# A change to a kernel

A Trainium2 kernel in Tile. Each change is traced through the code before it is run; then its result is given, and at the end why.

## The inputs

From the reference program:

~~~python
D_MODEL = 1024
BATCH = 1
SEQ = 512
DEPTH = 2
GRID_W = 64
CTX_LEN = 256
HEAD_DIM = 64
D_MIX = D_MODEL
RWKV_WIDTH = D_MIX // 4
RWKV_HEADS = RWKV_WIDTH // HEAD_DIM
RWKV_LORA_W = 64
RWKV_LORA_A = 64
RWKV_LORA_G = 128
RWKV_IN = 3 * RWKV_WIDTH + RWKV_LORA_W + RWKV_LORA_A + RWKV_LORA_G
RWKV_SPLITS = (RWKV_WIDTH, 2 * RWKV_WIDTH, 3 * RWKV_WIDTH, 3 * RWKV_WIDTH + RWKV_LORA_W, 3 * RWKV_WIDTH + RWKV_LORA_W + RWKV_LORA_A)
CONV_W = 3
GN_EPS = 64e-5
S5_WIDTH = D_MIX // 4
S5_CH = 16
S5_GROUPS = S5_WIDTH // S5_CH
S5_STATE = 64
ATT_WIDTH = D_MIX - RWKV_WIDTH - S5_WIDTH
ATT_HEADS = ATT_WIDTH // HEAD_DIM
ATT_KV_HEADS = 2
ATT_GQ = ATT_HEADS // ATT_KV_HEADS
WINDOW = 128
ATT_BLOCK = 128
ROPE_BASE = 10000.0
IN_SPLITS = (RWKV_IN, RWKV_IN + S5_WIDTH, RWKV_IN + S5_WIDTH + ATT_WIDTH, RWKV_IN + S5_WIDTH + ATT_WIDTH + ATT_KV_HEADS * HEAD_DIM)
D_IN = IN_SPLITS[-1] + ATT_KV_HEADS * HEAD_DIM
N_GROUPS = 4
EXPERTS_PER_GROUP = 8
TOP_K_EXPERT = 2
N_MOD = 6
~~~

The reference program's inputs, by name, type and shape:

~~~text
x: float32 [1, 512, 1024]
c: float32 [1, 1024]
ctx: float32 [1, 256, 1024]
c_ctx: float32 [1024]
w_mod: float32 [2, 1024, 6144]
b_mod: float32 [2, 6144]
w_in: float32 [2, 1024, 2048]
rwkv_conv: float32 [2, 3, 1024]
rwkv_w0: float32 [2, 2, 256]
rwkv_w2: float32 [2, 2, 64, 256]
rwkv_a0: float32 [2, 2, 256]
rwkv_a2: float32 [2, 2, 64, 256]
rwkv_g2: float32 [2, 128, 256]
rwkv_k_k: float32 [2, 256]
rwkv_k_a: float32 [2, 256]
rwkv_r_k: float32 [2, 4, 64]
rwkv_gn_w: float32 [2, 256]
rwkv_gn_b: float32 [2, 256]
s5_lam_re: float32 [2, 2, 16, 64]
s5_lam_im: float32 [2, 2, 16, 64]
s5_log_dt: float32 [2, 2, 16]
s5_b_re: float32 [2, 16, 64, 16]
s5_b_im: float32 [2, 16, 64, 16]
s5_c_re: float32 [2, 16, 16, 64]
s5_c_im: float32 [2, 16, 16, 64]
s5_d: float32 [2, 256]
s5_glu_w: float32 [2, 256, 256]
s5_glu_b: float32 [2, 256]
attn_sink: float32 [2, 8]
w_out: float32 [2, 1024, 1024]
ln1_g: float32 [2, 1024]
ln1_b: float32 [2, 1024]
ln2_g: float32 [2, 1024]
ln2_b: float32 [2, 1024]
router_group_w: float32 [2, 1024, 4]
router_group_b: float32 [2, 4]
router_expert_w: float32 [2, 1024, 32]
router_expert_b: float32 [2, 32]
expert_w_gate: float32 [2, 32, 1024, 512]
expert_w_up: float32 [2, 32, 1024, 512]
expert_w_down: float32 [2, 32, 512, 1024]
~~~

## The kernel

This version passes the check below. Parts that the changes do not touch are left out, as marked.

~~~python
import itertools
import math
from contextlib import ExitStack
import numpy as np
import concourse.bass as bass
import concourse.tile as tile
from concourse import mybir
from concourse.masks import make_identity
F32 = mybir.dt.float32
BF = mybir.dt.bfloat16
I32 = mybir.dt.int32
F32R = mybir.dt.float32r
# ... lines 13 to 17 left out
D = 1024
CT, LT = 256, 512
T = CT + LT
# ... lines 21 to 25 left out
class K:
    def __init__(self, tc, a):
        self.tc, self.nc, self.a = tc, tc.nc, a
        self.dr = {}
        self.stream = ('m', 8)
    def dram(self, name, shape, dt=F32):
        if name not in self.dr:
            self.dr[name] = self.nc.dram_tensor(name, shape, dt).ap()
        return self.dr[name]
    def bank(self):
        return self.ps.tile([128, 512], F32, name='b_' + self.stream[0], tag='b_' + self.stream[0], bufs=self.stream[1])
    def pool(self, name, st, **kw):
        return st.enter_context(self.tc.tile_pool(name=name, bufs=1, **kw))
# ... lines 39 to 42 left out
def row(ap):
    return ap.rearrange("(o n) -> o n", o=1)
# ... lines 45 to 62 left out
def mod_c(k):
    nc = k.nc
    cc = k.cp.tile([128, 8, 32], F32, name='cc')
    nc.vector.memset(cc, 0.0)
    t = k.cp.tile([128, 2, 8], F32, name='ct')
# ... lines 68 to 71 left out
    pm = k.cp.tile([128, 4, 32], F32, name='pm')
    nc.gpsimd.iota(pm, pattern=[[-32, 4], [-1, 32]], base=0, channel_multiplier=1, allow_small_or_imprecise_dtypes=True)
    nc.vector.tensor_scalar(pm, pm, 0.0, None, op0=ALU.is_equal)
    k.sel = k.cp.tile([128, 2], F32, name='sel')
    nc.vector.tensor_reduce(k.sel, pm[:, :, 0:2].rearrange("p g s -> p s g"), axis=AX.X, op=ALU.add)
    k.cols = []
    for l in range(2):
        bc = k.cp.tile([128, 16], F32, name='bmc%d' % l)
        nc.scalar.dma_start(bc, k.a['b_mod'][l, 0:2048].rearrange("(j p) -> p j", p=128))
        k.cols.append((k.cp.tile([128, 2, 8, 2], F32, name='cols%d' % l), bc))
def mod_unit(k, l, mp, c0, n, bufs=2):
# ... lines 83 to 86 left out
    p, p2 = b[:, 0:n], b[:, n:]
    for kk in range(8):
        g = kk % 4
        nc.tensor.matmul(p[32 * g:32 * g + 32, :], k.cc[:, kk, :], wt[:, kk, :], start=kk < 4, stop=kk >= 4, tile_position=(0, 32 * g))
    r = mp.tile([128, n], F32, name='mres', bufs=bufs)
    nc.scalar.copy(r, p)
    v = c0 // 1024
    if n == 512:
        p2 = k.bank()
    if v < 2:
        cols, bc = k.cols[l]
        j0, m = c0 // 128, n // 128
        for j in range(m):
            nc.tensor.matmul(p2[:, 2 * j:2 * j + 2], r[:, 128 * j:128 * j + 128], k.sel, start=True, stop=True)
        nc.vector.scalar_tensor_tensor(cols[:, v, j0 % 8:j0 % 8 + m, :], p2[:, 0:2 * m].rearrange("p (j s) -> p j s", s=2), float(v),
                                       bc[:, j0:j0 + m, None].to_broadcast([128, m, 2]), op0=ALU.add, op1=ALU.add)
        return
    nc.tensor.matmul(p2[0:2, 0:n], k.sel, r, start=True, stop=True)
    b = mp.tile([2, n], F32, name='bmr', bufs=bufs)
    nc.scalar.dma_start(b, row(k.a['b_mod'][l, c0:c0 + n]).to_broadcast([2, n]))
    o = mp.tile([2, n], F32, name='mrow', bufs=bufs)
    nc.vector.scalar_tensor_tensor(o, p2[0:2, 0:n], 1.0 if v == 4 else 0.0, b, op0=ALU.add, op1=ALU.add)
    nc.scalar.dma_start(k.dram('modrow%d' % l, [2, 4, 1024])[:, v - 2, c0 % 1024:c0 % 1024 + n], o)
def x_tile(k, l, xT, i, x):
# ... lines 111 to 113 left out
    for h in range(2):
# ... lines 115 to 117 left out
        for j in range(4):
# ... lines 119 to 122 left out
            else:
                nc.scalar.activation(o, p[:, 128 * j:128 * j + 128], AF.Identity, bias=cols[:, 0, kk, q:q + 1], scale=cols[:, 1, kk, q:q + 1])
def proj(k, l, pp, xT, sink, tiles):
# ... lines 126 to 128 left out
    wt, at = None, None
    for m in tiles:
        if at != m // 4:
            at = m // 4
            if (l, at) in k.win:
                wt = k.win[l, at]
            else:
                wt = k.win[l, at] = pp.tile([128, 8, 512], F32, name='win', bufs=2)
                nc.sync.dma_start(wt, w[:, :, at * 512:at * 512 + 512])
# ... lines 138 to 145 left out
def rwkv_consts(k):
    nc, c = k.nc, k.cp
    k.cum, k.msk = [], []
    for d in range(2):
# ... lines 150 to 155 left out
        s = c.tile([128, 2, 64], F32, name='msk%d' % d)
        st = ALU.is_gt if d == 0 else ALU.is_lt
        for h in range(2):
            r = slice(64 * h, 64 * h + 64)
            nc.vector.tensor_scalar(s[r, 0, :], k.jp[r, r], 0.0, None, op0=st)
            nc.vector.tensor_scalar(s[r, 1, :], k.jp[r, r], 0.0, None, op0=op)
        k.msk.append(s)
    k.blk = c.tile([128, 2], F32, name='blk')
    nc.vector.memset(k.blk, 0.0)
    for h in range(2):
        nc.vector.memset(k.blk[64 * h:64 * h + 64, h:h + 1], -EM05)
    k.hpm = c.tile([128, 2], F32, name='hpm')
    nc.vector.memset(k.hpm, 0.0)
    for h in range(2):
# ... lines 170 to 189 stand in the diff
    for j in range(3):
        k.nc.scalar.dma_start(cv[:, :, j], k.a['rwkv_conv'][l, j].rearrange("(m p) -> p m", p=128))
    return cv
def conv_sink(k, P, cv, cvd, m, s, p, n):
    nc = k.nc
    c0 = SEGS[s][0]
    o = P.tile([128, 512], F32, name='cvs', bufs=3)
    nc.scalar.activation(o[:, :n], p[:, :n], AF.Copy, scale=cv[:, m, 1:2])
    nc.vector.scalar_tensor_tensor(o[:, 1:n], p[:, 0:n - 1], cv[:, m, 0:1], o[:, 1:n], op0=ALU.mult, op1=ALU.add)
    nc.vector.scalar_tensor_tensor(o[:, 0:n - 1], p[:, 1:n], cv[:, m, 2:3], o[:, 0:n - 1], op0=ALU.mult, op1=ALU.add)
    to_tiles(k, cvd, m, c0, n, o)
# ... lines 201 to 229 stand in the diff
        if out:
            GL[i] = P.tile([128, 128], F32, name='gl%d' % i)
            A.activation(GL[i], Cv[:, 7, :], AF.Tanh, scale=0.5)
# ... lines 233 to 247 stand in the diff
        o = slice(128 * m0, 512)
        A.copy(rk[:, o], p[:, o])
        r, kt = rk[:, 0:256], rk[:, 256:512]
        p = k.bank()
        for m in range(2):
            tr(k, p[:, m * 128:m * 128 + 128], Cv[:, 4 + m, :])
        VT[i] = P.tile([128, 256], F32, name='vt%d' % i)
        A.copy(VT[i], p[:, 0:256])
        kk = Q.tile([128, 256], F32, name='kk', bufs=2)
        sq = Q.tile([128, 256], F32, name='sq', bufs=1)
        G.tensor_tensor(kk, kt, pb['k_k'], op=ALU.mult)
        G.tensor_tensor(sq, kk, kk, op=ALU.mult)
        ss = Q.tile([128, 4], F32, name='ss', bufs=2)
        V.tensor_reduce(ss, sq.rearrange("p (h n) -> p h n", h=4), axis=AX.X, op=ALU.add)
# ... lines 262 to 265 left out
        for d in range(2):
            nc.tensor.matmul(c[:, 256 * d:256 * d + 256], k.cum[d], sg[:, 256 * d:256 * d + 256], start=True, stop=True)
        pg = k.bank()
        for d in range(2):
            for q in range(2):
                j = d * 2 + q
                nc.tensor.matmul(pg[:, 2 * j:2 * j + 2], sg[:, 256 * d + 128 * q:256 * d + 128 * q + 128], k.blk, start=True, stop=True)
        gc = P.tile([128, 8], F32, name='gc%d' % i)
        A.activation(gc, pg[:, 0:8], AF.Exp)
# ... lines 275 to 292 stand in the diff
            ks = Q.tile([128, 256], F32, name='ks', tag='sq', bufs=1)
            G.tensor_tensor(ks, kd[:, 0], kd[:, 1], op=ALU.add)
            G.tensor_tensor(ks, ks, pb['r_k'], op=ALU.mult)
            G.tensor_tensor(ks, ks, r, op=ALU.mult)
            bon[i] = P.tile([128, 4], F32, name='b4_%d' % i)
            V.tensor_reduce(bon[i], ks.rearrange("p (h n) -> p h n", h=4), axis=AX.X, op=ALU.add)
            V.tensor_tensor(rh, rh, r[:, None, :].to_broadcast([128, 2, 256]), op=ALU.mult)
        kh, bt = kd, av
# ... lines 301 to 352 stand in the diff
        G.memset(Bm, 0.0)
# ... lines 354 to 361 stand in the diff
            G.memset(x.rearrange("p i t -> p (i t)")[:, r0:32 * n:33], 1.0)
        for j in range(31, 0, -1):
            w = 32 - j
            x = Xh[:, j - R:j - R + 1, j:32] if j >= R else Xl[:, j:j + 1, j:32]
            for eng, t, y, r0, r1 in ((V, tm, Xh, R, j), (G, tl, Xl, 0, min(j, R))):
                n = r1 - r0
                if n > 0:
                    eng.tensor_tensor(t[:, 0:n, j:32], Bm[:, r0:r1, j:j + 1].to_broadcast([112, n, w]), x.to_broadcast([112, n, w]), op=ALU.mult)
                    eng.tensor_tensor(y[:, 0:n, j:32], y[:, 0:n, j:32], t[:, 0:n, j:32], op=ALU.subtract)
        V.tensor_copy(tm[:, :, R:32], Xh.rearrange("p i t -> p t i"))
        G.tensor_copy(tm[:, :, 0:R], Xl.rearrange("p i t -> p t i"))
        for q in range(2):
            f, v = slice(24 * q, 24 * q + 24), slice(64 + 24 * q, 88 + 24 * q)
            nc.sync.dma_start(dblk(inv_o, s0, q)[:, 0:R], Xl[f])
            nc.sync.dma_start(dblk(inv_o, s0, q)[:, R:32], Xh[f])
            nc.scalar.dma_start(dblk(inv_o, s0 + 24, q), tm[v])
# ... lines 378 to 452 stand in the diff
                nc.tensor.matmul(p3[64 * hp:64 * hp + 64, 64 * q:64 * q + 64], kb[:, 64 * h:64 * h + 64], vu[:, 64 * h:64 * h + 64],
                                 start=True, stop=True)
                yield
            gc, gm = GM[i]
            t = Q.tile([128, 2, 64], F32, name='st%d' % d, bufs=2)
            pv = p3[:, 0:128].rearrange("p (q v) -> p q v", q=2)
            if n:
                V.tensor_tensor(t, pv, S0[1], op=ALU.add)
            else:
                V.tensor_copy(t, pv)
            yield
            sb = Q.tile([128, 2, 2, 64], F32, name='sb%d' % d, bufs=2)
            g = gm.rearrange("p (e q c) h -> p e q c h", e=2, q=2)[:, d, :, cp, :]
            V.tensor_tensor(sb, t[:, :, None, :].to_broadcast([128, 2, 2, 64]), g[:, :, :, None].to_broadcast([128, 2, 2, 64]), op=ALU.mult)
            sn = Q.tile([128, 2, 64], F32, name='sn%d' % d, bufs=2)
            g = gc.rearrange("p (e q c) -> p e q c", e=2, q=2)[:, d, :, cp]
            G.tensor_tensor(sn, t, g[:, :, None].to_broadcast([128, 2, 64]), op=ALU.mult)
            S[d] = (sb, sn)
# ... lines 471 to 485 stand in the diff
            Ytm[i] = P.tile([128, 256], F32, name='y', bufs=5)
        y = Ytm[i]
        if c in seen:
            V.tensor_tensor(y[own], p4[own, 0:256], y[own], op=ALU.add)
        else:
# ... lines 491 to 497 stand in the diff
        h4 = lambda z: z.rearrange("p (h n) -> p h n", h=4)
        for j, i in enumerate(tiles):
            y = Ytm[i]
            V.tensor_reduce(mv[:, j], h4(y), axis=AX.X, op=ALU.add)
            V.tensor_scalar(mv[:, j], mv[:, j], 1.0 / 64, None, op0=ALU.mult)
            V.tensor_tensor(h4(y), h4(y), mv[:, j, :, None].to_broadcast([128, 4, 64]), op=ALU.subtract)
            s2 = Q.tile([128, 256], F32, name='sq', bufs=1)
            G.tensor_tensor(s2, y, y, op=ALU.mult)
            V.tensor_reduce(vv[:, j], h4(s2), axis=AX.X, op=ALU.add)
        vf = vv.rearrange("p a h -> p (a h)")
        G.tensor_scalar(vf, vf, 1.0 / 64, 64e-5, op0=ALU.mult, op1=ALU.add)
        G.tensor_tensor(vf, vf, k.mh[:, 0:4 * n], op=ALU.pow)
        for j, i in enumerate(tiles):
            y = Ytm[i]
            V.tensor_tensor(h4(y), h4(y), vv[:, j, :, None].to_broadcast([128, 4, 64]), op=ALU.mult)
            G.tensor_tensor(y, y, pb['gn_w'], op=ALU.mult)
            G.tensor_tensor(y, y, pb['gn_b'], op=ALU.add)
            s2 = Q.tile([128, 256], F32, name='sq', bufs=1)
            V.tensor_tensor(h4(s2), h4(VT[i]), bon[i][:, :, None].to_broadcast([128, 4, 64]), op=ALU.mult)
            G.tensor_tensor(y, y, s2, op=ALU.add)
            p = k.bank()
            nc.tensor.matmul(p[:, 0:256], GL[i], g2, start=True, stop=True)
            V.tensor_tensor(y, y, p[:, 0:256], op=ALU.mult)
# ... lines 521 to 571 stand in the diff
    z = zp.tile([128, 3072], F32, name='zinv')
    nc.gpsimd.memset(z, 0.0)
    nc.sync.dma_start(k.dram('inv_out', [96, 64, 64]).rearrange("a i t -> (a i t)").rearrange("(p x) -> p x", p=128), z)
def rope_tables():
    f = np.float32
    inv = (f(10000.0) ** (-np.arange(16, dtype=f) / f(16))).astype(f)
# ... lines 578 to 581 left out
def attn_consts(k):
    nc, c = k.nc, k.cp
# ... lines 584 to 590 left out
def attention(k, l, st, qd, kvd, yd):
    nc = k.nc
    V, A, G = nc.vector, nc.scalar, nc.gpsimd
    P = k.pool('att', st)
    emit_ctx = l == 0
    sink = P.tile([128, 8], F32, name='sink')
    A.dma_start(sink, row(k.a['attn_sink'][l]).to_broadcast([128, 8]))
    vt = P.tile([128, 6, 128], F32, name='vta')
    for q in range(0, 6, 3):
# ... lines 600 to 604 left out
        A.copy(vt[:, q:q + 3, :], p[:, 0:384].rearrange("p (j t) -> p j t", j=3))
    def rope(x, turned, i, n):
        rp = P.tile([128, 2, 128], F32, name='rope', bufs=1)
        A.dma_start(rp, k.a['rope'][:, :, 128 * i:128 * i + 128].rearrange("s p t -> p s t"))
        sh = [128, n, 128]
        G.tensor_tensor(turned, turned, rp[:, 1:2, :].to_broadcast(sh), op=ALU.mult)
        V.tensor_tensor(x, x, rp[:, 0:1, :].to_broadcast(sh), op=ALU.mult)
        V.tensor_tensor(x, x, turned, op=ALU.add)
    kd = P.tile([128, 2, T], F32, name='kd')
    for h in range(2):
        A.dma_start(kd[64 * h:64 * h + 64], kvd[:, 0, :].rearrange("(v p) t -> p v t", p=64))
    for i in range(4):
        t = P.tile([128, 2, 128], F32, name='kr', tag='qr', bufs=1)
        c = slice(CT + 128 * i, CT + 128 * i + 128)
# ... lines 619 to 622 left out
        rope(kd[:, :, c], t, i, 2)
    def block(q, keys):
        nk = len(keys)
        w = min(128 * nk, 512)
        qb = P.tile([128, 4, 128], F32, name='qb', bufs=2)
# ... lines 628 to 636 left out
        for r in range(2):
            PT = {}
            for v in range(2):
# ... lines 640 to 642 left out
                for e in range(2):
# ... lines 644 to 646 left out
                    while c < nk:
# ... lines 648 to 650 left out
                        dst = a[:, 128 * c:128 * f] if c < 4 else b[:, 128 * e:128 * e + 128]
                        nc.tensor.matmul(dst, lhs, kd[64 * r:64 * r + 64, v, 128 * keys[c][0]:128 * keys[f - 1][0] + 128],
                                         start=c == 0 or (c == 4 and e == 0), stop=True, skip_group_check=True)
                        c = f
                    for c, (t, m) in enumerate(keys):
                        if m is not None:
                            nc.tensor.matmul(a[:, 128 * c:128 * c + 128], k.idb, k.band[m], start=False, stop=True, skip_group_check=True)
                    V.tensor_reduce(mx[:, 0, e:e + 1], a[:, 0:w], axis=AX.X, op=ALU.max)
                    aa.append(a)
                sm = P.tile([128, 4, 2], F32, name='sm', bufs=3)
                src = mx[:, 0]
                if b is not None:
                    V.tensor_reduce(mx[:, 1], b[:, 0:256].rearrange("p (e t) -> p e t", e=2), axis=AX.X, op=ALU.max)
                    V.tensor_tensor(mx[:, 0], mx[:, 0], mx[:, 1], op=ALU.max)
                sk = sink[:, 4 * v + r:4 * v + r + 3:2]
                V.scalar_tensor_tensor(sm[:, 0], src, 0.125, sk, op0=ALU.mult, op1=ALU.max)
                V.tensor_scalar(sm[:, 1], sm[:, 0], -1.0, None, op0=ALU.mult)
                G.tensor_tensor(sm[:, 3], sk, sm[:, 0], op=ALU.subtract)
# ... lines 669 to 671 left out
                for e in range(2):
                    t = P.tile([128, 640], F32, name='pr', bufs=3)
                    A.activation(t[:, 0:w], aa[e][:, 0:w], AF.Exp, bias=sm[:, 1, e:e + 1], scale=0.125, accum_out=s2[:, 0, e:e + 1])
# ... lines 675 to 712 left out
    V = k.nc.vector
# ... lines 714 to 717 left out
    V.tensor_scalar(t, r, 1.4426950408889634, MAGIC, op0=ALU.mult, op1=ALU.add)
# ... lines 719 to 721 left out
    V.tensor_scalar(t, t, 127.0, 8388608.0, op0=ALU.add, op1=ALU.mult)
# ... lines 723 to 725 left out
    V.tensor_scalar(p, r, cs[7], cs[6], op0=ALU.mult, op1=ALU.add)
    for j in range(5, -1, -1):
        V.tensor_tensor(p, p, r, op=ALU.mult)
        V.tensor_scalar(p, p, cs[j], None, op0=ALU.add)
    V.tensor_tensor(out, p, i.bitcast(F32), op=ALU.mult)
# ... lines 731 to 737 left out
def s5_params(k, l, P):
    nc, a = k.nc, k.a
    V, A, G = nc.vector, nc.scalar, nc.gpsimd
# ... lines 741 to 753 left out
        return P.tile([128, w], F32, name=n)
    def mul(o, x, y):
        V.tensor_tensor(o, x, y, op=ALU.mult)
# ... lines 757 to 760 left out
    V.tensor_scalar(q, r, 0.15915494309189535, MAGIC, op0=ALU.mult, op1=ALU.add)
    V.tensor_scalar(q, q, -MAGIC, None, op0=ALU.add)
    for c in (-6.28125, -1.9340515136718750e-3, -1.2556659146741148e-6):
        V.scalar_tensor_tensor(r, q, c, r, op0=ALU.mult, op1=ALU.add)
# ... lines 765 to 770 left out
    ar, ai = P.tile([128, 9, 32], F32, name='s_ar'), P.tile([128, 9, 32], F32, name='s_ai')
# ... lines 772 to 778 left out
        V.tensor_tensor(o_r, o_r, t, op=ALU.subtract)
        mul(o_i, x_r, y_i)
        mul(t, x_i, y_r)
        V.tensor_tensor(o_i, o_i, t, op=ALU.add)
# ... lines 783 to 788 left out
    c0, s0 = ph[:, 0], ph[:, 1]
    for n in range(9):
        if n < 2:
            c1, s1 = new('s_c%d' % n), new('s_s%d' % n)
        else:
            c1, s1 = rc[:, n - 2], rs[:, n - 2]
        cmul(c1, s1, c0, s0, c0, s0, t4[:, 0])
        c0, s0 = c1, s1
# ... lines 797 to 804 left out
    V.tensor_tensor(den, den, t, op=ALU.add)
# ... lines 806 to 810 left out
    V.tensor_tensor(cr, cr, t, op=ALU.add)
# ... lines 812 to 814 left out
    V.tensor_tensor(ci, ci, t, op=ALU.subtract)
# ... lines 816 to 839 left out
    return dict(ar=ar, ai=ai, ais=ais, rc=rc, rs=rs, m8=m8, cr=cr, cs=cs, B=B, C=C)
def s5_tables(k, l, d, hf, z, P, Kc):
    nc = k.nc
    V, A, G = nc.vector, nc.scalar, nc.gpsimd
# ... lines 844 to 852 left out
        V.tensor_tensor(bb[n], bb[n], t, op=ALU.add if n == 0 else ALU.subtract)
# ... lines 854 to 860 left out
    order = (lambda x: rev(pw(x, 0, 8))) if d == 0 else (lambda x: pw(x, 0, 8))
    V.tensor_tensor(ep, order(z['ar'])[:, :, :, None].to_broadcast(s4), bb[0][:, :, None, :].to_broadcast(s4), op=ALU.mult)
    V.tensor_tensor(tp, order(z['ais'])[:, :, :, None].to_broadcast(s4), bb[1][:, :, None, :].to_broadcast(s4), op=ALU.mult)
    G.tensor_tensor(ep, ep, tp, op=ALU.add)
    em = [P.tile([128, 8, 128], F32, name='s_em%d' % n, bufs=1) for n in range(2)]
    for q in range(2):
# ... lines 867 to 870 left out
        pv = p.rearrange("p (g h x) -> p g h x", g=4, h=2)
# ... lines 872 to 879 left out
    V.tensor_tensor(l1, pw(z['ar'], 0, 9)[:, :, :, None].to_broadcast(s9), c1[:, :, None, :].to_broadcast(s9), op=ALU.mult)
    V.tensor_tensor(t9, pw(z['ai'], 0, 9)[:, :, :, None].to_broadcast(s9), c2[:, :, None, :].to_broadcast(s9), op=ALU.mult)
    G.tensor_tensor(l1, l1, t9, op=ALU.add)
# ... lines 883 to 910 left out
        V.tensor_tensor(t1, t1, x, op=ALU.subtract)
        G.tensor_tensor(t2, S[:, :, 0:e], pc, op=ALU.mult)
        G.tensor_tensor(y, C[:, :, 0:e], pS, op=ALU.mult)
        G.tensor_tensor(t2, t2, y, op=ALU.add)
# ... lines 915 to 921 left out
def s5(k, l, P, uF, yd):
    nc, a = k.nc, k.a
    V, A, G = nc.vector, nc.scalar, nc.gpsimd
# ... lines 925 to 933 left out
    for m in range(2):
        for s, (c0, n) in enumerate(SEGS):
# ... lines 936 to 940 left out
            sg = P.tile([128, 512], F32, name='s_sg', bufs=2)
# ... lines 942 to 944 left out
def s5_half(k, l, hf, P, z, uF, zT):
    nc, a = k.nc, k.a
    V, A, G = nc.vector, nc.scalar, nc.gpsimd
# ... lines 948 to 952 left out
    for s0 in (0, 4):
# ... lines 954 to 956 left out
        pv = p[0:96, :].rearrange("p (s g c) -> p g s c", s=4, g=8)
# ... lines 958 to 964 left out
    py = [k.bank() for _ in range(2)]
    for d in range(2):
# ... lines 967 to 970 left out
        for q in range(2):
            g4 = slice(4 * q, 4 * q + 4)
            for n, dst in ((0, E), (1, E2)):
# ... lines 974 to 976 left out
                pv = p[:, 0:384].rearrange("p (g j) -> p g j", g=4)
                tab = w['C'] if n == 0 else w['S']
                for m0, js in segs:
                    src = pv[:, :, js]
                    m = slice(m0, m0 + src.shape[2])
                    V.tensor_tensor(dst[:, g4, m], src, tab[:, g4, m], op=ALU.mult)
        G.tensor_tensor(E, E, E2, op=ALU.add)
# ... lines 984 to 986 left out
        GS = P.tile([128, 8, 96], F32, name='s_GS', bufs=1)
        for dst, tab, eng in ((GC, w['C'], V), (GS, w['S'], G)):
# ... lines 989 to 1013 left out
def brow(k, P, name, src, n=D, bufs=1):
# ... lines 1015 to 1017 left out
def layer_norm(k, P, t, g, b):
    nc = k.nc
    st = P.tile([128, 2, 6], F32, name='ln_st', bufs=2)
# ... lines 1021 to 1030 left out
class Route:
    def __init__(self, k, l, P, W, NT):
        nc, a, self.k, self.l, self.P, self.W = k.nc, k.a, k, l, P, W
# ... lines 1034 to 1045 left out
        return self.P.tile(s, dt, name='r_' + n, bufs=bufs)
    def first_of(self, out, val, mx, rev, tmp, n):
        V = self.k.nc.vector
        V.scalar_tensor_tensor(tmp, val, mx, rev, op0=ALU.is_equal, op1=ALU.mult)
        m = self.new('fo%d' % n, [128, 1])
        V.tensor_reduce(m, tmp, axis=AX.X, op=ALU.max)
        V.tensor_scalar(out, tmp, m, None, op0=ALU.is_equal)
    def tile(self, t, hT):
        k, nc, new = self.k, self.k.nc, self.new
        V = nc.vector
# ... lines 1056 to 1076 left out
        V.tensor_reduce(m1, e8, axis=AX.X, op=ALU.max)
# ... lines 1078 to 1080 left out
        V.tensor_reduce(m2, e8b, axis=AX.X, op=ALU.max)
        self.first_of(o[:, 1], e8b, m2, k.rev8, t8, 8)
        w = self.w[:, :, t]
        V.tensor_tensor(d, m2, m1, op=ALU.subtract)
        nc.scalar.activation(d, d, AF.Exp)
        V.scalar_tensor_tensor(den, d, 1.0, gs, op0=ALU.add, op1=ALU.mult)
# ... lines 1087 to 1091 left out
        A = new('A', [128, 32], BF)
# ... lines 1093 to 1096 left out
        rk, tm, pf, pos = new('rk', [128, 32]), new('tm', [128, 2, 32]), new('pf', [128, 2]), new('pos', [128, 2], I32)
# ... lines 1098 to 1102 left out
        V.tensor_reduce(pf, tm, axis=AX.X, op=ALU.add)
# ... lines 1104 to 1110 left out
    def finish(self):
        k, nc, W = self.k, self.k.nc, self.W
        V = nc.vector
# ... lines 1114 to 1116 left out
        V.tensor_tensor(cnt, self.base, k.eb, op=ALU.subtract)
        V.tensor_tensor(tv, cnt[:, :, None].to_broadcast([128, 32, 11]), k.thr[:, None, :].to_broadcast([128, 32, 11]), op=ALU.is_gt)
        V.tensor_reduce(nf, tv, axis=AX.X, op=ALU.add)
# ... lines 1120 to 1133 left out
        pv = p[:, 0:32 * (NB + 2)].rearrange("p (b e) -> p b e", e=32)
# ... lines 1135 to 1153 left out
        G = nc.gpsimd
# ... lines 1155 to 1167 left out
def mix_out(k, l, P, rt, yd, x_src, x1, hd):
# ... lines 1169 to 1181 left out
        k.stream = ('m', 4)
# ... lines 1183 to 1186 left out
    def rest(i):
# ... lines 1188 to 1190 left out
        gt, sh, sc = rows[s]
        xt = P.tile([128, D], F32, name='xt', bufs=1)
# ... lines 1193 to 1197 left out
        nc.vector.scalar_tensor_tensor(t, xt, ALPHA, t, op0=ALU.mult, op1=ALU.add)
# ... lines 1199 to 1202 left out
        nc.gpsimd.tensor_tensor(h, t, sc, op=ALU.mult)
# ... lines 1204 to 1207 left out
        k.stream = ('r', 4)
# ... lines 1209 to 1220 left out
NB = 3
# ... lines 1222 to 1246 left out
def tokens_T(k, M, xg):
# ... lines 1248 to 1251 left out
    for q in range(2):
        p = k.bank()
        pv = p.rearrange("p (k t) -> p k t", k=4)
# ... lines 1255 to 1276 left out
    py = k.bank()
# ... lines 1278 to 1285 left out
class Weights:
# ... lines 1287 to 1289 left out
        self.src = [(a['expert_w_gate'][l], {'k': 8}, FE), (a['expert_w_up'][l], {'k': 8}, FE), (a['expert_w_down'][l], {'p': 128}, D)]
    def tile(self):
        i = self.n % sum(n for _, n in self.pools)
        self.n += 1
        for q, (P, n) in enumerate(self.pools):
            if i < n:
                return P.tile([128, 4096], F32, name='w%d' % q, bufs=n)
            i -= n
    def fetch(self, e, j):
        src, kw, f = self.src[j]
# ... lines 1300 to 1360 left out
def combine(k, l, P, w, yb, x1, put):
    nc, a = k.nc, k.a
    yf = yb.rearrange("(r h) d -> r (h d)", h=2)
    mr = k.dram('modrow%d' % l, [2, 4, 1024])
# ... lines 1365 to 1367 left out
    for i in range(t0, 6):
        s = 1 if i < 2 else 0
        if s not in gts:
            gts[s] = brow(k, P, 'g2%d' % s, mr[s, 3])
# ... lines 1372 to 1376 left out
        nc.scalar.activation(u, u, AF.Copy, scale=w[:, 0, t:t + 1])
# ... lines 1378 to 1382 left out
def input_side(k, l, XT, xT):
    nc = k.nc
    dr = {n: k.dram(n + str(l), s) for n, s in (('cvd', [6, 128, 8, 128]), ('qd', [6, 128, 4, 128]), ('kvd', [128, 2, T]), ('yd', [6, 128, 8, 128]))}
    with ExitStack() as st:
        S = k.pool('s5', st)
        W = k.pool('win', st)
        cv = conv_weights(k, l, S)
        uF = S.tile([128, 2, T], F32, name='uF')
        def sink(m, s, p, n):
            c0 = SEGS[s][0]
            if m < 8:
                conv_sink(k, W, cv, dr['cvd'], m, s, p, n)
                return
            if m < 10:
                nc.scalar.copy(uF[:, m - 8, c0:c0 + n], p[:, :n])
                return
            o = W.tile([128, 512], F32, name='qs', bufs=2)
            (nc.scalar.copy if m % 2 else nc.vector.tensor_copy)(o[:, :n], p[:, :n])
            if m < 14:
                to_tiles(k, dr['qd'], m - 10, c0, n, o, nc.scalar)
            else:
                nc.scalar.dma_start(dr['kvd'][:, m - 14, c0:c0 + n], o[:, :n])
        k.win = {}
        k.stream = ('m', 3)
        proj(k, l, W, xT, sink, (8, 9))
        k.stream = ('s', 5)
        s5(k, l, S, uF, dr['yd'])
        k.stream = ('m', 3)
        proj(k, l, W, xT, sink, (10, 11, 0, 1, 2, 3, 4, 5, 6, 7, 12, 13, 14, 15))
    return dr
def trunk(tc, a, out):
    k = K(tc, a)
    nc = k.nc
    with ExitStack() as st:
        k.cp = k.pool('c', st)
# ... lines 1418 to 1426 left out
        x2 = k.dram('x2', [T, D])
        sX = ExitStack()
        X = k.pool('xt', sX)
        xT = X.tile([128, 8, T], F32, name='xT')
        with ExitStack() as s1:
            psum(s1)
            k.stream = ('m', 8)
# ... lines 1434 to 1446 left out
        for l in range(2):
            NTOK = T if l == 0 else LT
            hd, yb, x1 = k.dram('hd%d' % l, [NTOK, D]), k.dram('yb%d' % l, [3072, 512]), k.dram('x1_%d' % l, [NTOK, D])
            with ExitStack() as s1:
                psum(s1)
                dr = input_side(k, l, X, xT)
            sX.close()
            with ExitStack() as s1:
                psum(s1)
                RW = k.pool('rw', s1)
                pb, wa, g2 = rwkv_weights(k, l, RW)
                fill = lambda n: None
                if l == 0:
                    mp = k.pool('mod', s1)
                    units = iter([(q, c0) for q in range(2) for c0 in range(2048 if q == 0 else 0, 6144, 128)])
# ... lines 1462 to 1469 stand in the diff
                WL = k.pool('lay', s1)
                W1 = k.pool('w1', s1)
                wts = Weights(k, l, W1, 6)
                with ExitStack() as s2:
                    psum(s2)
                    P = k.pool('mix', s2)
                    rt = Route(k, l, P, WL, NTOK // 128)
                    mix_out(k, l, P, rt, dr['yd'], x_in if l == 0 else (lambda i: x2[128 * i:128 * i + 128]), x1, hd)
                for e in range(2):
                    wts.get(e)
                with ExitStack() as s2:
                    psum(s2)
                    k.stream = ('m', 8)
# ... lines 1483 to 1485 left out
            if l == 0:
                sX = ExitStack()
                X = k.pool('xt', sX)
                xT = X.tile([128, 8, T], F32, name='xT')
# ... lines 1490 to 1495 left out
            with ExitStack() as s1:
                psum(s1)
                k.stream = ('m', 8)
                combine(k, l, k.pool('cmb', s1), rt.w, yb, x1, put)
_INS = ['x', 'c', 'ctx', 'c_ctx', 'w_mod', 'b_mod', 'w_in', 'rwkv_conv', 'rwkv_w0', 'rwkv_w2', 'rwkv_a0', 'rwkv_a2',
        'rwkv_g2', 'rwkv_k_k', 'rwkv_k_a', 'rwkv_r_k', 'rwkv_gn_w', 'rwkv_gn_b', 's5_lam_re', 's5_lam_im', 's5_log_dt',
# ... lines 1502 to 1518 left out
~~~

## The check

Each version is built for the chip and then run in the instruction-level simulator with its race detector on. The run must end, and the outputs must be finite and agree with the reference within bounds. A version can fail by a data race, a semaphore race, a deadlock, NaN or inf, wrong values, a read of memory that it has not written, or a refusal by the build. The simulator fills memory that was never written with NaN and refuses most reads of bytes that still belong to an earlier tile. Tile gives a tile its slot at its first write; tiles of one tag take their slots in the order in which the code first writes them, while other ready work may be reordered; a deadlock over slots is found when the kernel is built.

## Change 1, to the kernel above

~~~diff
--- before.py
+++ after.py
@@ -170,20 +170,20 @@
         nc.vector.memset(k.hpm[64 * h:64 * h + 64, h:h + 1], 1.0)
 def rwkv_weights(k, l, rp):
     nc, a = k.nc, k.a
+    wa = rp.tile([128, 2, 256], F32, name='wa2')
+    nc.scalar.dma_start(wa[0:64], a['rwkv_w2'][l].rearrange("d r n -> r d n"))
+    nc.scalar.dma_start(wa[64:128], a['rwkv_a2'][l].rearrange("d r n -> r d n"))
+    g2 = rp.tile([128, 256], F32, name='g2')
+    nc.scalar.dma_start(g2, a['rwkv_g2'][l])
     pb = {}
+    for n in ('w0', 'a0'):
+        pb[n] = rp.tile([128, 512], F32, name='b_' + n)
+        nc.scalar.dma_start(pb[n], row(a['rwkv_' + n][l].rearrange("d n -> (d n)")).to_broadcast([128, 512]))
     for n, w in (('k_k', 256), ('k_a', 256), ('gn_w', 256), ('gn_b', 256)):
         pb[n] = rp.tile([128, w], F32, name='b_' + n)
         nc.scalar.dma_start(pb[n], row(a['rwkv_' + n][l]).to_broadcast([128, w]))
     pb['r_k'] = rp.tile([128, 256], F32, name='b_rk')
     nc.scalar.dma_start(pb['r_k'], row(a['rwkv_r_k'][l].rearrange("h n -> (h n)")).to_broadcast([128, 256]))
-    for n in ('w0', 'a0'):
-        pb[n] = rp.tile([128, 512], F32, name='b_' + n)
-        nc.scalar.dma_start(pb[n], row(a['rwkv_' + n][l].rearrange("d n -> (d n)")).to_broadcast([128, 512]))
-    wa = rp.tile([128, 2, 256], F32, name='wa2')
-    nc.scalar.dma_start(wa[0:64], a['rwkv_w2'][l].rearrange("d r n -> r d n"))
-    nc.scalar.dma_start(wa[64:128], a['rwkv_a2'][l].rearrange("d r n -> r d n"))
-    g2 = rp.tile([128, 256], F32, name='g2')
-    nc.scalar.dma_start(g2, a['rwkv_g2'][l])
     return pb, wa, g2
 def conv_weights(k, l, P):
     cv = P.tile([128, 8, 3], F32, name='cvw')
@@ -201,29 +201,31 @@
 def to_tiles(k, d, m, c0, n, o, eng=None):
     i = c0 // 128
     (eng or k.nc.sync).dma_start(d[i:i + n // 128, :, m, :].rearrange("i p t -> p i t"), o[:, :n].rearrange("p (i t) -> p i t", t=128))
-def rwkv(k, l, st, cvd, pb, wa, g2, yd, FS, CS, fill=lambda n: None):
+def rwkv(k, l, st, cvd, pb, wa, g2, yd, streams, fill=lambda n: None):
     nc, tc = k.nc, k.tc
     emit_ctx = l == 0
     P = k.pool('rwA', st)
     Q = k.pool('rwB', st)
     V, G, A = nc.vector, nc.gpsimd, nc.scalar
-    kbd = k.dram('kbd%d' % l, [6, 128, 2, 2, 256])
+    rec = k.dram('rec%d' % l, [12, 2, 128, 1024])
+    sca = k.dram('sca%d' % l, [12, 8, 128, 64])
+    atd = k.dram('atd%d' % l, [12, 128, 2, 256])
     def sigmoid(t):
         A.activation(t, t, AF.Tanh, scale=0.5)
         V.tensor_scalar(t, t, 0.5, 0.5, op0=ALU.mult, op1=ALU.add)
-    AR, SC, X, GM, VT, GL = {}, {}, {}, {}, {}, {}
+    GM, VT, GL = {}, {}, {}
+    SB = 3
+    FS, GS, CS = streams
     bon, Ytm = {}, {}
-    inv_d = k.dram('inv_in', [96, 64, 64])
     inv_o = k.dram('inv_out', [96, 64, 64])
     inv_t = k.dram('inv_t', [96, 32, 32])
-    order = (0, 1, 2, 5, 3, 4)
     batches = (((0, 1, 2), (0, 1, 5)), ((3, 4, 5), (2, 3, 4)))
     slot = {(i, d): 6 * b + 3 * d + j for b in range(2) for d in range(2) for j, i in enumerate(batches[b][d])}
     F = {}
     def front(i):
         out = emit_ctx or i >= 2
         k.stream = FS
-        Cv = Q.tile([128, 8, 128], F32, name='cvt', tag='f4', bufs=3)
+        Cv = Q.tile([128, 8, 128], F32, name='cvt', tag='f4', bufs=2)
         m0, m1 = (0, 8) if out else (2, 7)
         nc.sync.dma_start(Cv[:, m0:m1, :], cvd[i, :, m0:m1, :])
         A.activation(Cv[0:64, 6, :], Cv[0:64, 6, :], AF.Tanh)
@@ -233,15 +235,15 @@
             V.tensor_scalar(GL[i], GL[i], 0.5, 0.5, op0=ALU.mult, op1=ALU.add)
         p = k.bank()
         nc.tensor.matmul(p, Cv[0:64, 6, :], wa[0:64].rearrange("r d n -> r (d n)"), start=True, stop=True)
-        sg = Q.tile([128, 512], F32, name='sg', bufs=1)
+        sg = Q.tile([128, 512], F32, name='sg', bufs=2)
         V.tensor_tensor(sg, p, pb['w0'], op=ALU.add)
         sigmoid(sg)
         p = k.bank()
         nc.tensor.matmul(p, Cv[64:128, 6, :], wa[64:128].rearrange("r d n -> r (d n)"), start=True, stop=True)
-        av = Q.tile([128, 2, 256], F32, name='av', bufs=2)
+        av = Q.tile([128, 2, 256], F32, name='av', bufs=3)
         V.tensor_tensor(av.rearrange("p d n -> p (d n)"), p, pb['a0'], op=ALU.add)
         sigmoid(av)
-        rk = Q.tile([128, 512], F32, name='rk', bufs=1)
+        rk = Q.tile([128, 512], F32, name='rk', bufs=2)
         p = k.bank()
         for m in range(m0, 4):
             tr(k, p[:, m * 128:m * 128 + 128], Cv[:, m, :])
@@ -275,18 +277,18 @@
         gm = P.tile([128, 8, 2], F32, name='gm%d' % i)
         G.tensor_tensor(gm, gc[:, :, None].to_broadcast([128, 8, 2]), k.hpm[:, None, :].to_broadcast([128, 8, 2]), op=ALU.mult)
         GM[i] = (gc, gm)
-        kd = Q.tile([128, 2, 256], F32, name='kd', bufs=2)
+        kd = Q.tile([128, 2, 256], F32, name='kd', bufs=3)
         V.scalar_tensor_tensor(kd, av, -1.0, pb['k_a'][:, None, :].to_broadcast([128, 2, 256]), op0=ALU.add, op1=ALU.mult)
         V.scalar_tensor_tensor(kd, kd, 1.0, kt[:, None, :].to_broadcast([128, 2, 256]), op0=ALU.add, op1=ALU.mult)
         cm = c.rearrange("p (d n) -> p d n", d=2)
-        at = Q.tile([128, 2, 256], F32, name='e1', bufs=2)
+        at = Q.tile([128, 2, 256], F32, name='e1', bufs=3)
         e2 = Q.tile([128, 2, 256], F32, name='e2')
         V.scalar_tensor_tensor(at, sg.rearrange("p (d n) -> p d n", d=2), EM05, cm, op0=ALU.mult, op1=ALU.add)
         A.activation(at, at, AF.Exp)
         A.activation(e2, cm, AF.Exp, scale=-1.0)
         rh = None
         if out:
-            rh = Q.tile([128, 2, 256], F32, name='e3', bufs=2)
+            rh = Q.tile([128, 2, 256], F32, name='e3', bufs=3)
             A.activation(rh, cm, AF.Exp)
         V.tensor_tensor(at, at, kk[:, None, :].to_broadcast([128, 2, 256]), op=ALU.mult)
         if out:
@@ -301,52 +303,64 @@
         V.tensor_tensor(kh, kd, e2, op=ALU.mult)
         G.tensor_tensor(bt, av, e2, op=ALU.mult)
         G.tensor_tensor(bt, bt, kk[:, None, :].to_broadcast([128, 2, 256]), op=ALU.mult)
-        nc.scalar.dma_start(kbd[i, :, 0], kh)
-        nc.scalar.dma_start(kbd[i, :, 1], bt)
+        for d in range(2):
+            z = slot[i, d]
+            for src, r, c, q in ((kh[:, d], 0, 0, nc.scalar), (bt[:, d], 64, 0, nc.scalar), (VT[i], 0, 256, nc.sync)):
+                q.dma_start(rec[z, :, r:r + 64, c:c + 256], src)
+            nc.sync.dma_start(atd[z, :, 0], at[:, d, :])
         F[i] = at, rh, bt, kh
     def back(i):
         out = emit_ctx or i >= 2
-        k.stream = FS
+        k.stream = GS
         at, rh, bt, kh = F.pop(i)
         n = 2 if out else 1
+        vv = Q.tile([64, 2, 256], F32, name='vv', bufs=2)
+        nc.scalar.dma_start(vv, rec[slot[i, 0], :, 0:64, 256:512].rearrange("c t x -> t c x"))
         for d in range(2):
-            ar = P.tile([128, 2, 2, 128], F32, name='ar', bufs=8)
+            z = slot[i, d]
+            ar = Q.tile([128, 2, 2, 2, 64], F32, name='ar', bufs=2)
             p = k.bank()
             for s, src in ((0, at), (1, rh))[0:n]:
                 for q in range(2):
                     tr(k, p[:, 256 * s + q * 128:256 * s + q * 128 + 128], src[:, d, q * 128:q * 128 + 128])
-            A.copy(ar[:, :, 0:n, :], p[:, 0:256 * n].rearrange("p (s q t) -> p q s t", s=n, q=2))
-            AR[i, d] = ar
-            bk = Q.tile([128, 2, 4, 64], F32, name='bk', bufs=2)
+                A.copy(ar[:, s].rearrange("p c q t -> p q c t"), p[:, 256 * s:256 * s + 256].rearrange("p (q c t) -> p q c t", q=2, c=2))
+            if out:
+                nc.scalar.dma_start(rec[z, :, :, 640:768].rearrange("c p x -> p c x"), ar[:, 1].rearrange("p c q t -> p c (q t)"))
+            bk = Q.tile([128, 2, 2, 2, 64], F32, name='bk', bufs=2)
             p = k.bank()
             for s, src in ((0, bt), (1, kh)):
                 for q in range(2):
                     tr(k, p[:, 256 * s + q * 128:256 * s + q * 128 + 128], src[:, d, q * 128:q * 128 + 128])
                 pv = p[:, 256 * s:256 * s + 256].rearrange("p (q c t) -> p q c t", q=2, c=2)
-                A.copy(bk[:, :, 0::3, :] if s else bk[:, :, 1:3, :], pv)
+                A.copy(bk[:, :, :, 1 - s, :], pv)
+            sc = Q.tile([128, 2, 2, 2, 2, 64], F32, name='sc', bufs=2)
             for hp in range(2):
                 r_ = slice(64 * hp, 64 * hp + 64)
                 p = k.bank()
                 pv = p.rearrange("p (c q s t) -> p c q s t", c=2, q=2, s=2)
                 for q in range(2):
                     for cp in range(2):
-                        nc.tensor.matmul(pv[:, cp, q, 0:n, :], bk[r_, q, 2 * cp:2 * cp + 2, :].rearrange("p s t -> p (s t)"),
-                                         ar[r_, q, 0:n, 64 * cp:64 * cp + 64], start=True, stop=True)
-                sc = P.tile([128, 2, 2, 2, 64], F32, name='sc', bufs=16)
-                V.tensor_tensor(sc.rearrange("p c q s t -> p (c q) s t")[:, :, 0:n, :], p.rearrange("p (c s t) -> p c s t", c=4, s=2)[:, :, 0:n, :],
-                                k.msk[d][:, None, 0:n, :].to_broadcast([128, 4, n, 64]), op=ALU.mult)
-                SC[i, d, hp] = sc
-                s0 = slot[i, d] * 8
+                        nc.tensor.matmul(pv[:, cp, q, 0:n, :], bk[r_, q, cp].rearrange("p s t -> p (s t)"),
+                                         ar[r_, 0:n, cp, q, :], start=True, stop=True)
+                for s in range(n):
+                    V.tensor_tensor(sc[:, s, :, hp], pv[:, :, :, s, :], k.msk[d][:, None, s:s + 1, :].to_broadcast([128, 2, 2, 64]), op=ALU.mult)
+            nc.sync.dma_start(sca[z].rearrange("a p t -> p a t"), sc[:, 0].rearrange("p c h q t -> p (c h q) t"))
+            if out:
+                nc.sync.dma_start(rec[z, :, :, 768:1024].rearrange("c p x -> p c x"), sc[:, 1].rearrange("p c h q t -> p c (h q t)"))
+            p = k.bank()
+            for h in range(4):
+                q, hp = divmod(h, 2)
                 for cp in range(2):
-                    oth = slice(64 - 64 * cp, 128 - 64 * cp)
-                    dst = inv_d[s0 + 4 * cp:s0 + 4 * cp + 4].rearrange("(q h) i t -> h i q t", h=2)[hp]
-                    nc.sync.dma_start(dst, sc[oth, cp, :, 0, :])
+                    nc.tensor.matmul(p[64 * cp:64 * cp + 64, 64 * h:64 * h + 64], sc[0:64, 0, cp, hp, q, :], vv[:, cp, 64 * h:64 * h + 64], start=True, stop=True)
+            r1 = Q.tile([128, 256], F32, name='r1', bufs=2)
+            A.copy(r1, p[:, 0:256])
+            nc.scalar.dma_start(atd[z, :, 1], r1)
     def dblk(ap, s0, q):
         return bass.AP(tensor=ap.tensor, offset=ap.offset + s0 * 4096 + 2080 * q, ap=[[4096, 24], [64, 32], [1, 32]])
     def inverse(b):
-        R = 6
-        Bm = Q.tile([112, 32, 32], F32, name='Bm', tag='f4', bufs=3)
-        tm = Q.tile([112, 32, 32], F32, name='itm', tag='f4', bufs=3)
+        R = 4
+        Bm = Q.tile([112, 32, 32], F32, name='Bm')
+        tm = Q.tile([112, 32, 32], F32, name='itm')
         Xl = Q.tile([112, R, 32], F32, name='Xl')
         Xh = Q.tile([112, 32 - R, 32], F32, name='Xh')
         tl = Q.tile([112, R, 32], F32, name='tl')
@@ -354,8 +368,10 @@
         V.memset(tm, 0.0)
         s0 = b * 48
         for q in range(2):
-            nc.sync.dma_start(Bm[24 * q:24 * q + 24], dblk(inv_d, s0, q))
-            nc.scalar.dma_start(tm[64 + 24 * q:88 + 24 * q], dblk(inv_d, s0 + 24, q))
+            for d, t, o in ((0, Bm, 24 * q), (1, tm, 64 + 24 * q)):
+                src = bass.AP(tensor=sca.tensor, offset=sca.offset + (6 * b + 3 * d) * 65536 + (64 + 32 * q) * 64 + 32 * q,
+                              ap=[[8192, 24], [64, 32], [1, 32]])
+                (nc.scalar if d else nc.sync).dma_start(t[o:o + 24], src)
         V.tensor_copy(Bm[64:112], tm[64:112].rearrange("p i t -> p t i"))
         for x, r0, n in ((Xl, 0, R), (Xh, R, 32 - R)):
             G.memset(x, 0.0)
@@ -378,75 +394,74 @@
         nc.sync.dma_start(inv_t[s0:s0 + 24], tm[0:24])
         nc.scalar.dma_start(inv_t[s0 + 24:s0 + 48, 0:R], Xl[88:112])
         nc.scalar.dma_start(inv_t[s0 + 24:s0 + 48, R:32], Xh[88:112])
-        for d in range(2):
-            for i in batches[b][d]:
-                if not (b == 1 and i == (5, 2)[d]):
-                    full_inverse(i, d)
-    def full_inverse(i, d):
-        k.stream = FS
-        s0 = slot[i, d] * 8
-        x = P.tile([128, 4, 64], F32, name='x', bufs=6)
-        t = Q.tile([128, 4, 32], F32, name='xt', bufs=2)
+    def solve(i, d):
+        k.stream = CS
+        z = slot[i, d]
+        s0 = z * 8
+        u, v = 64 + 32 * d, 32 - 32 * d
+        ab = Q.tile([128, 8, 32], F32, name='ab', bufs=SB)
+        nc.sync.dma_start(ab[u:u + 32], sca[z, :, u:u + 32, v:v + 32].rearrange("a p t -> p a t"))
+        at = Q.tile([128, 2, 256], F32, name='atl', bufs=SB)
+        nc.scalar.dma_start(at, atd[z])
+        x = Q.tile([128, 4, 64], F32, name='x', bufs=SB)
         for cp in range(2):
-            o = 64 - 64 * cp
-            nc.sync.dma_start(x[o:o + 64], inv_o[s0 + 4 * cp:s0 + 4 * cp + 4].rearrange("h i t -> i h t"))
-            nc.scalar.dma_start(t[o + 32 * d:o + 32 * d + 32], inv_t[s0 + 4 * cp:s0 + 4 * cp + 4].rearrange("h i t -> i h t"))
-        X[i, d] = x
+            nc.sync.dma_start(x[64 * cp:64 * cp + 64], inv_o[s0 + 4 * cp:s0 + 4 * cp + 4].rearrange("h i t -> i h t"))
+        t = Q.tile([128, 8, 32], F32, name='xt', bufs=SB)
+        nc.scalar.dma_start(t[u:u + 32], inv_t[s0:s0 + 8].rearrange("h i t -> i h t"))
         p = k.bank()
         w = Q.tile([128, 4, 32], F32, name='xw', bufs=2)
         for cp in range(2):
-            o = 64 - 64 * cp
-            u, v = o + 32 * d, o + 32 - 32 * d
+            v = 64 * cp + 32 - 32 * d
             for h in range(4):
-                q, hp = divmod(h, 2)
-                nc.tensor.matmul(p[v:v + 32, 32 * h:32 * h + 32], SC[i, d, hp][u:u + 32, cp, q, 0, 32 - 32 * d:64 - 32 * d],
-                                 t[u:u + 32, h, :], start=True, stop=True, tile_position=(u, v))
+                nc.tensor.matmul(p[v:v + 32, 32 * h:32 * h + 32], ab[u:u + 32, 4 * cp + h, :],
+                                 t[u:u + 32, 4 * cp + h, :], start=True, stop=True, tile_position=(u, v))
             A.copy(w[v:v + 32], p[v:v + 32, 0:128].rearrange("p (h t) -> p h t", h=4))
         p = k.bank()
         for cp in range(2):
-            o = 64 - 64 * cp
-            u, v = o + 32 * d, o + 32 - 32 * d
+            u, v = 64 * cp + 32 * d, 64 * cp + 32 - 32 * d
             for h in range(4):
                 nc.tensor.matmul(p[u:u + 32, 32 * h:32 * h + 32], w[v:v + 32, h, :], x[v:v + 32, h, 32 - 32 * d:64 - 32 * d],
                                  start=True, stop=True, tile_position=(v, u))
             V.tensor_scalar(x[u:u + 32, :, 32 - 32 * d:64 - 32 * d], p[u:u + 32, 0:128].rearrange("p (h t) -> p h t", h=4), -1.0, None, op0=ALU.mult)
+        own = [slice(0, 64), slice(64, 128)]
+        heads = [(hq, 2 * (hq % 2) + hq // 2) for hq in range(4)]
+        xa = Q.tile([128, 2, 128], F32, name='xa', bufs=2)
+        W = Q.tile([128, 2, 256], F32, name='W', bufs=1)
+        for cp in range(2):
+            p = k.bank()
+            for hq, h in heads:
+                hp, q = divmod(hq, 2)
+                nc.tensor.matmul(p[64 * hp:64 * hp + 64, 64 * q:64 * q + 64], at[own[cp], 0, 64 * h:64 * h + 64], x[own[cp], hq, :], start=True, stop=True)
+            for hq, h in heads:
+                nc.tensor.matmul(p[64:128, 256 + 64 * h:320 + 64 * h], x[own[cp], hq, :], at[own[cp], 1, 64 * h:64 * h + 64], start=True, stop=True)
+            A.activation(xa[:, cp], p[:, 0:128], AF.Copy, scale=-1.0)
+            V.tensor_scalar(W[64:128, cp], p[64:128, 256:512], -1.0, None, op0=ALU.mult)
+        nc.scalar.dma_start(rec[z, :, :, 512:640].rearrange("c p x -> p c x"), xa)
+        nc.sync.dma_start(rec[z, :, 64:128, 256:512].rearrange("c t x -> t c x"), W[64:128])
     chain = (tuple(range(12)), (3, 2, 1, 0, 11, 10, 9, 8, 7, 6, 5, 4))
     S = [None, None]
     seen = set()
     def step(n, d):
         c = chain[d][n]
         i, cp = divmod(c, 2)
-        own, oth = slice(64 * cp, 64 * cp + 64), slice(64 - 64 * cp, 128 - 64 * cp)
+        own, lo = slice(64 * cp, 64 * cp + 64), slice(64, 128)
         emit = emit_ctx or i >= 2
-        vt = VT[i]
         S0 = S[d]
+        R = Q.tile([128, 1024], F32, name='rec%d' % d, bufs=2)
+        f = 1024 if emit else 640
+        nc.sync.dma_start(R[:, 0:f], rec[slot[i, d], cp, :, 0:f])
+        kb, vu, xa, rf = R[:, 0:256], R[:, 256:512], R[:, 512:640], R[:, 640:768]
+        sc = R[:, 768:1024].rearrange("p (h t) -> p h t", h=4)
+        if n:
+            k.stream = (FS, GS)[d]
+            p2 = k.bank()
+            for q in range(2):
+                nc.tensor.matmul(p2[lo, 128 * q:128 * q + 128], xa[:, 64 * q:64 * q + 64], S0[0][:, q].rearrange("p h v -> p (h v)"), start=True, stop=True)
+                yield
+            V.tensor_tensor(vu[lo], p2[lo, 0:256], vu[lo], op=ALU.add)
+            yield
         if n < 11:
-            kb = Q.tile([128, 256], F32, name='kb%d' % d, bufs=2)
-            nc.sync.dma_start(kb[own], kbd[i, own, 0, d, :])
-            nc.sync.dma_start(kb[oth], kbd[i, own, 1, d, :])
-        vu = Q.tile([128, 256], F32, name='vu%d' % d, bufs=2)
-        G.tensor_copy(vu[own], vt[own])
-        p1 = k.bank()
-        if n:
-            for q in range(2):
-                nc.tensor.matmul(p1[oth, 128 * q:128 * q + 128], AR[i, d][:, q, 0, own], S0[0][:, q].rearrange("p h v -> p (h v)"),
-                                 start=q == 0, stop=False, skip_group_check=True)
-                yield
-        for h in range(4):
-            q, hp = divmod(h, 2)
-            nc.tensor.matmul(p1[oth, 64 * h:64 * h + 64], SC[i, d, hp][own, cp, q, 0, :], vt[own, 64 * h:64 * h + 64],
-                             start=not n and h == 0, stop=True, skip_group_check=True)
-            yield
-        r1 = Q.tile([128, 256], F32, name='r1%d' % d, bufs=2)
-        A.copy(r1[oth], p1[oth, 0:256])
-        yield
-        p2 = k.bank()
-        for h in range(4):
-            nc.tensor.matmul(p2[oth, 64 * h:64 * h + 64], X[i, d][oth, h, :], r1[oth, 64 * h:64 * h + 64], start=True, stop=True)
-            yield
-        A.activation(vu[oth], p2[oth, 0:256], AF.Copy, scale=-1.0)
-        yield
-        if n < 11:
+            k.stream = (FS, GS)[d]
             p3 = k.bank()
             for h in (0, 2, 1, 3) if d else (1, 3, 0, 2):
                 q, hp = divmod(h, 2)
@@ -471,15 +486,16 @@
             yield
         if not emit:
             return
+        k.stream = (FS, GS)[d]
         p4 = k.bank()
         if n:
             for q in range(2):
-                nc.tensor.matmul(p4[own, 128 * q:128 * q + 128], AR[i, d][:, q, 1, own], S0[0][:, q].rearrange("p h v -> p (h v)"),
+                nc.tensor.matmul(p4[own, 128 * q:128 * q + 128], rf[:, 64 * q:64 * q + 64], S0[0][:, q].rearrange("p h v -> p (h v)"),
                                  start=q == 0, stop=False, skip_group_check=True)
                 yield
         for h in range(4):
             q, hp = divmod(h, 2)
-            nc.tensor.matmul(p4[own, 64 * h:64 * h + 64], SC[i, d, hp][:, cp, q, 1, :], vu[:, 64 * h:64 * h + 64],
+            nc.tensor.matmul(p4[own, 64 * h:64 * h + 64], sc[:, 2 * hp + q, :], vu[:, 64 * h:64 * h + 64],
                              start=not n and h == 0, stop=True, skip_group_check=True)
             yield
         if i not in Ytm:
@@ -491,7 +507,7 @@
             A.copy(y[own], p4[own, 0:256])
             seen.add(c)
     def finish(tiles):
-        k.stream = FS
+        k.stream = CS
         n = len(tiles)
         mv = Q.tile([128, n, 4], F32, name='gmv', bufs=2)
         vv = Q.tile([128, n, 4], F32, name='gvv', bufs=2)
@@ -521,51 +537,48 @@
             p = k.bank()
             for m in range(2):
                 tr(k, p[:, 128 * m:128 * m + 128], y[:, 128 * m:128 * m + 128])
-            o = Q.tile([128, 256], F32, name='yo', bufs=2)
+            o = Q.tile([128, 256], F32, name='yo', bufs=1)
             A.copy(o, p[:, 0:256])
             nc.scalar.dma_start(yd[i, :, 0:2, :], o.rearrange("p (m t) -> p m t", m=2))
     groups = {3: (0, 1), 9: (3, 4), 11: (2, 5)}
     def steps(ns):
         for n in ns:
             live = [step(n, d) for d in range(2)]
-            k.stream = CS
             while live:
                 live = [s for s in live if next(s, s) is not s]
             if n in groups and (emit_ctx or n > 3):
                 finish(groups[n])
     def filler(n):
-        k.stream = FS
+        k.stream = CS
         fill(n)
+    def solves(b):
+        for j in range(3):
+            for d in range(2):
+                solve(batches[b][d][j], d)
     front(0)
     front(1)
     back(0)
     front(2)
-    filler(4)
     back(1)
     front(5)
-    filler(4)
     back(2)
-    filler(4)
+    front(3)
     back(5)
     inverse(0)
-    filler(12)
-    steps((0, 1))
-    front(3)
-    steps((2,))
-    filler(4)
     front(4)
-    steps((3,))
-    filler(4)
     back(3)
     back(4)
+    solves(0)
+    filler(20)
     inverse(1)
-    filler(12)
+    filler(20)
+    for n in range(4):
+        steps((n,))
+        filler(3)
+    solves(1)
     for n in range(4, 12):
         steps((n,))
-        if n == 5:
-            full_inverse(5, 0)
-            full_inverse(2, 1)
-        filler(5)
+        filler(3)
     filler(99)
 def zero_inv(k, zp):
     nc = k.nc
@@ -1462,8 +1475,8 @@
                     def fill(n):
                         for q, c0 in itertools.islice(units, n):
                             mod_unit(k, q, mp, c0, 128)
-                rwkv(k, l, s1, dr['cvd'], pb, wa, g2, dr['yd'], ('m', 3), ('c', 2), fill)
-                k.stream = ('a', 3)
+                rwkv(k, l, s1, dr['cvd'], pb, wa, g2, dr['yd'], (('f', 2), ('g', 2), ('c', 2)), fill)
+                k.stream = ('a', 2)
                 with ExitStack() as s2:
                     attention(k, l, s2, dr['qd'], dr['kvd'], dr['yd'])
             with ExitStack() as s1:
~~~

### Trace

1. The diff, hunk by hunk.
 - `rwkv_weights`: the same tiles and DMAs, reordered (`wa2`, `g2`, `w0`, `a0` first).
 - `rwkv` head: `kbd`, `inv_in`, `AR`, `SC`, `X` go. DRAM `rec` [12,2,128,1024], `sca` [12,8,128,64] and `atd` [12,128,2,256] come. Three bank streams are unpacked, and `f4` falls to 2 bufs.
 - `front`: bufs of `sg`, `rk` become 2; `av`, `kd`, `e1`, `e3` become 3. `kh`, `bt`, `VT`, `at` go to `rec` and `atd`.
 - `back`: stream `GS`; `ar`, `bk`, `sc` re-laid; new `vv`, `r1`.
 - `inverse`: `R = 4`; `Bm` and `itm` get their own tags; blocks are read from `sca`.
 - `full_inverse` becomes `solve`, which writes `xa` and `W` to `rec`.
 - `step`: one `rec` load per direction; banks from `(FS, GS)[d]`.
 - `finish`, `filler`: stream `CS`; the schedule is rewritten.
 - `trunk`: streams `('f', 2), ('g', 2), ('c', 2)`; attention's stream goes from `('a', 3)` to `('a', 2)`.

2. `rwkv_weights`: does anything read a tile before its DMA? All tiles are returned together and used only in `rwkv`; the order of DMAs does not matter to their readers.

3. Space. Removed: `ar` 16 KiB, `sc` 32, `x` 6, old `xt` 1, `kb` 4, `vu` 4, `r1` 4, `f4` 12, `yo` 1, in all 80 KiB per partition. Added: `f4`, `Bm`, `itm` 16, the extra front buffers 12, `ar` 4, `sc` 8, `vv` 4, `r1` 2, the `SB` tiles 15, `xa` 2, `W` 2, `rec0`/`rec1` 16, in all 81 KiB. Growth is about 1 KiB; the full total cannot be formed.

4. `front` buffers. The order is front 0, 1, back 0, front 2, back 1, front 5, back 2, front 3. At most two or three results are unread when a new `av`, `kd`, `e1` is written; the fourth front follows back 0. Three slots suffice. In `FS` the banks of `c` and `pg` can be live together, which is two; the line allocating `c` is left out, but nothing printed needs a third there.

5. `rec` writes. `rec[z, :, r:r + 64, c:c + 256]` is [2,64,256] and each source is [128,256]: equal element counts, row 64c+t in the same order. Tokens land as intended. Whether the builder insists on equal ranks is not settled by the printed lines.

6. `back` layout. `bk[:, :, :, 1 - s, :]` puts `bt` (s=0) in half 1 and `kh` in half 0, so score rows 0–63 are `kh` and 64–127 are `bt`. The `rec` rows use the same split for both chunks. `sca` index is 4c+2hp+q. For z=0, cp=1, hp=1, q=0 it is 6. A tile that is not `out` leaves `sc[:, 1]` unwritten, and both its DMA and its reader (`f = 640`) skip it. `r1` multiplies rows 0:64 of `sc` by `vv` rows 0:64 from the `VT` part of `rec[slot[i, 0]]`, written in `front`. All 128 rows of `r1` are written.

7. `inverse` address: (6b+3d)·65536 + (64+32q)·64 + 32q with [8192,24]. A slot is 8·128·64 = 65536 bytes' worth of elements, so 24 blocks are three slots. Row 64+32q, column 32q is the `bt` diagonal block. For b=0 slots 0–5 are tiles 0,1,2 and 0,1,5; backs 0,1,2,5 precede. For b=1 backs 3 and 4 precede. With `R = 4`, `Xl` ones lie at 0,33,66,99 and `Xh` ones start at 4: the diagonal.

8. Correcting a word in step 7: 65536 counts elements, not bytes; `ap` offsets count elements, so the address holds.

9. `solve`. For d=0, u=64 and v=32: `ab[64:96]` takes rows 64–95, columns 32–63; `xt` uses the same partitions. Outputs go to 32 and 96, then back to 0 and 64; different row tiles write different quadrants there, and the Trainium skill's PSUM page ties measured collisions to the same bank × quadrant. `heads` maps hq=1 to h=2, matching 2hp+q. `xa` becomes −atᵀX and `W` −Xᵀr1, so `p2 + vu[lo]` equals the former `-Xᵀ(A S0 + r1)`. At n=0 `vu[lo]` is `W` alone.

10. `step`. At n=0, d=1 uses chunk 3 (tile 1), solved in `solves(0)`; at n=4 tiles 2 and 5, in batch 0; at n=5 the same tiles; n=6 needs tile 3 and slot (5,1)'s successor tile 4, solved in `solves(1)` before n=4. Each generator sets `k.stream` directly before `k.bank()`, so interleaving does not mix streams. `vu` has one PSUM input on VectorE. Banks `p2`, `p3`, `p4` each drain without waiting on a later one.

11. Fill counts: 80 units are 20+20+12+24, and `filler(99)` takes the rest. Every unit is issued.

12. PSUM total: f2+g2+c2+a2 = 8 banks, as 3+2+3 was. It fits.

13. Attention on `('a', 2)`: how many banks does it hold at once? For one v, `aa` collects two score banks: `aa.append(a)` for e=0,1. With five keys (`pr` is 640 wide; two context tiles and a window), the fifth goes to `b[:, 128 * e:128 * e + 128]`, one tile shared by both e, its first write flagged `(c == 4 and e == 0)`. The lines allocating `a` and `b` are left out; the old three streams filled all eight banks, and `('a', 3)` equals this count, so `k.bank()` on the current stream is what fits.

14. Follow one v with five keys. e=0: `a0` first written, slot 0; `b` first written by c=4, slot 1. e=1: `a1` needs a slot. `a0` is freed only after `A.activation(t[:, 0:w], aa[e][:, 0:w], AF.Exp, bias=sm[:, 1, e:e + 1], ...)`. That bias comes from `sm[:, 1]`, computed from `src = mx[:, 0]` over both e, after `V.tensor_tensor(mx[:, 0], mx[:, 0], mx[:, 1], op=ALU.max)`. `mx[:, 0, 1:2]` is the reduction of `a1`. `b` is read by `V.tensor_reduce(mx[:, 1], b[:, 0:256]...)` only after e=1 wrote its half, and its exponential comes later still. So `a1` waits for `a0` or `b`, and both wait for `a1`. Tiles of one tag are first written in code order, so no reordering frees a slot. With three slots `a1` took the third; with two the cycle closes.

15. Weighing. The recurrence rewrite traces through consistently; its open point is the DMA rank in step 5. The attention stream is the certain fault on every schedule, provided the unseen allocations use `k.bank()`, as the bank count indicates. The forecast is a slot deadlock, found when the kernel is built.

Verdict before the run: it deadlocks (chance of passing: 12 in 100).

### Result

The version deadlocked.

~~~text
DeadlockException: Deadlock detected!
Tile qb_7188 (needed by I-7189, InstDMACopy from kernel.py::641) is waiting for a slot of tag 'qb' (without tag= or offset=, a tile's tag is its name) of pool 'att' (bufs=2); all of that tag's slots are held by qb_6672, qb_6926.
Tile b_a_6694 (needed by I-6695, InstMatmult from kernel.py::665) is waiting for a slot of tag 'b_a' (without tag= or offset=, a tile's tag is its name) of pool 'ps' (bufs=2); all of that tag's slots are held by b_a_6686, b_a_6687.
Tile w0_8834 (needed by I-8835, InstDMACopy from kernel.py::1315) is waiting for a slot of tag 'w0' (without tag= or offset=, a tile's tag is its name) of pool 'w1' (bufs=6); all of that tag's slots are held by w0_8288, w0_8290, w0_8292, w0_8294, w0_8296, w0_8298.
If the tiles on a line above must be live at the same time, raise bufs= for their tag or give some of them another tag.
  line 1528, in kernel: with tile.TileContext(nc) as tc:
~~~

## Trying a fix

Step 14 found this: `b_a_6694` is `a1`, and `b_a_6686`, `b_a_6687` hold both `b_a` slots; `qb_7188` and `w0_8834` likely wait behind it. Attention needs three banks, so `c` gives one up: each `c` user drains its bank before taking another.

~~~diff
--- before.py
+++ after.py
@@ -1476,6 +1476,6 @@
                         for q, c0 in itertools.islice(units, n):
                             mod_unit(k, q, mp, c0, 128)
-                rwkv(k, l, s1, dr['cvd'], pb, wa, g2, dr['yd'], (('f', 2), ('g', 2), ('c', 2)), fill)
-                k.stream = ('a', 2)
+                rwkv(k, l, s1, dr['cvd'], pb, wa, g2, dr['yd'], (('f', 2), ('g', 2), ('c', 1)), fill)
+                k.stream = ('a', 3)
                 with ExitStack() as s2:
                     attention(k, l, s2, dr['qd'], dr['kvd'], dr['yd'])
~~~

The third slot holds `a1` while `a0` and `b` stay live, so the cycle opens. PSUM stays at 2+2+1+3 = 8 banks. `solve` and `finish` need one `c` bank at a time; `mod_unit` with n = 128 likely takes just one, although its allocation is left out. The deadlock may have hidden a wrong value in the rewritten recurrence. Chance of passing: 84 in 100.

The patched version passed the check.

The run confirms that a third `a` bank breaks the cycle and that one `c` bank suffices; it does not confirm that the held tiles were `a0` and `b`, and no chip ran it. That `mod_unit` takes one bank rested on left-out lines. The patch cures the fault for the check. It gives up the second `c` bank, so `solve`, `finish` and the fillers share one bank; a single `g` bank instead stayed untested.

## Why change 1 failed

The rule comes from the message: tiles live at the same time need that many `bufs` in their tag, or another tag. Tile's first writes in code order leave no way round it. Before the change `('a', 3)` protected these attention lines.

On a chip. The build stops while the instructions are being ordered, so no program exists and nothing reaches a chip.

The trace in hindsight. Step 14 decided the case. Steps 13 and 14 rested on left-out lines for the allocation of `a` and `b`, and step 13 also assumed five keys; the tag `b_a` confirms that attention's banks are the ones short. The open doubt in steps 5 and 15, a [128,256] source against a [2,64,256] part of `rec`, is settled: the patched version keeps that DMA and passes. Its pass also bears out what steps 4 to 10 conclude of the recurrence, since that code and its SBUF buffers are unchanged there. The exception is a wording in step 7, "bytes' worth", which was false; step 8 corrects it to elements.

To carry over. When a change lowers the `bufs` of a tag, as with the PSUM banks here, count in the untouched code too how many tiles of the shrunk tag are live before the first can be released, including a tile shared across inner-loop trips and reductions that join those trips.
